# A change to a kernel

A Trainium2 kernel in raw Bass. Each change is traced through the code before it is run; then its result is given, and at the end why.

## The inputs

From the reference program:

~~~python
D_MODEL = 1024
BATCH = 1
SEQ = 256
DEPTH = 2
HEAD_DIM = 64
A_Q_HEADS = 8
A_KV_HEADS = 2
A_GROUP = A_Q_HEADS // A_KV_HEADS
WINDOW = 128
BLOCK = 128
ROPE_THETA = 500000.0
ROPE_DIM = HEAD_DIM // 4
A_WIDTH = A_Q_HEADS * HEAD_DIM
KV_WIDTH = A_KV_HEADS * HEAD_DIM
B_GROUPS = 8
B_GROUP_DIM = 64
B_WIDTH = B_GROUPS * B_GROUP_DIM
CHUNK = 128
EVEN_IN_WIDTH = A_WIDTH + 2 * KV_WIDTH + 2 * B_WIDTH
EVEN_MIX_WIDTH = A_WIDTH + B_WIDTH
POOL_WINDOWS = (2, 4, 8, 16)
POOL_GROUPS = len(POOL_WINDOWS)
POOL_WIDTH = D_MODEL
POOL_GROUP_DIM = POOL_WIDTH // POOL_GROUPS
MEM_LEN = 256
X_HEADS = 4
X_HEAD_DIM = D_MODEL // X_HEADS
N_EXPERTS = 16
N_EXPERT_GROUPS = 4
EXPERTS_PER_GROUP = N_EXPERTS // N_EXPERT_GROUPS
TOP_K = 2
D_EXPERT = D_MODEL // 2
ALPHA = (2.0 * DEPTH) ** 0.25
BETA = (8.0 * DEPTH) ** -0.25
LN_EPS = 1e-5
GRID_W = 64
CTX_LEN = 256
N_MIXERS = 3
Q_BLOCK = 128
ROPE_BASE = 10000.0
NORM_EPS = 1e-6
DIFF_DH = 64
DIFF_HEADS = D_MODEL // (2 * DIFF_DH)
def setup_inputs(seed=0):
    out = dict(first_inputs(seed))
    for name, value in second_inputs(seed + 1).items():
        if name != "x":
            out[name + "_2"] = value
    return out
def setup_inputs(seed=0):
    import zlib
    import numpy as np
    out = dict(_drawn_inputs(seed))
    spreads = {}
    factors = {'l0_sinks': 8.0,
     'l0_sgu_ln_b': 5.392,
     'ada_b_2': 3.25,
     'norm1_g_2': 8.0,
     'norm2_g_2': 6.848,
     'diff_q_norm_2': 8.0,
     'diff_k_norm_2': 8.0,
     'diff_lambda_q1_2': 64.0,
     'diff_lambda_k1_2': 64.0,
     'diff_lambda_q2_2': 8.0,
     'diff_lambda_k2_2': 8.0,
     'diff_subln_2': 8.0,
     'gqa_q_norm_2': 8.0,
     'gqa_k_norm_2': 8.0}
    for name, (base, spread) in spreads.items():
        noise = np.random.default_rng([zlib.crc32(name.encode()), seed]).standard_normal(out[name].shape)
        drawn = base * np.exp(spread * noise) if base else spread * noise
        out[name] = jnp.asarray(drawn.astype(out[name].dtype))
    for name, factor in factors.items():
        out[name] = (out[name] * factor).astype(out[name].dtype)
    return out
~~~

## The kernel

This version passes the check below. Parts that the changes do not touch are left out, as marked.

~~~python
from contextlib import ExitStack
import math
import numpy as np
import concourse.bass as bass
from concourse import mybir
F32 = mybir.dt.float32
F32R = mybir.dt.float32r
I32 = mybir.dt.int32
ACT = mybir.ActivationFunctionType
ALU = mybir.AluOpType
AXX = mybir.AxisListType.X
P = 128
TOK = 256
NT = TOK // P
D = 1024
KC = D // P
TILE = 2048
RAW, RING = 4, 3
# ... lines 19 to 22 left out
LN_EPS, RMS_EPS = 1e-5, 1e-6
# ... lines 24 to 31 left out
G_DQ, G_DK, G_GQ, G_GK, G_COLS = 0, 1, 2, 3, 4
# ... lines 33 to 55 left out
SEQUENCE = []
# ... lines 57 to 82 left out
    def get(self, name):
        return self.n.get(name, 0)
    def add(self, name, k=1):
        self.n[name] = self.get(name) + k
    def at(self, name, offset=0):
# ... lines 88 to 102 left out
def build(nc, A, out):
    ctx = ExitStack()
    with ctx:
# ... lines 106 to 117 left out
        X = sb("X", [P, NT, D])
# ... lines 119 to 122 left out
        with nc.sbuf_tensor("he_plain", [P, 4, 512], F32) as he_plain:
            PX = he_plain
        he_hi = sb("he_hi", [P, 4, TOK], F32R)
        he_lo = sb("he_lo", [P, 4, TOK], F32R)
        H = sb("H", [P, NT, 2048])
        KT = sb("KT", [P, KC, 512])
        V = sb("V", [P, 4, D])
        QT = sb("QT", [P, KC, TOK])
        PB = sb("PB", [P, 4, 512])
# ... lines 132 to 157 left out
        mv = sb("mv", [P, NT, 2])
        ms = sb("ms", [P, 6])
# ... lines 160 to 162 left out
        hs = sb("hs", [P, 3, 32])
        rt = sb("rt", [P, 12, NT, N_EXP])
        route = sb("route", [1, 1], I32)
        PS = ctx.enter_context(nc.psum_tensor("PS", [P, 8, 512], F32))
# ... lines 167 to 171 left out
        wb_full, wb_freed = sem("wb_full"), sem("wb_freed")
# ... lines 173 to 179 left out
        stat_ready = sem("stat_ready")
# ... lines 181 to 187 left out
        prm_used = sem("prm_used")
# ... lines 189 to 191 left out
        head_copied, head_summed, head_root = sem("head_copied"), sem("head_summed"), sem("head_root")
# ... lines 193 to 206 left out
        PBf = PB[:, :, :].rearrange("p a b -> p (a b)")
# ... lines 208 to 221 left out
        HL, HC = H[:, :, 0:D], H[:, :, D:2 * D]
# ... lines 223 to 290 left out
        gqa_in, gqa_out = A["gqa_w_in_2"][0], A["gqa_w_out_2"][0]
# ... lines 292 to 315 left out
        for _, n, rows in mod_parts:
# ... lines 317 to 320 left out
        def _(sp):
            c = Count()
            def slot_wait(s):
                if RAW <= s < RAW + len(SEQUENCE):
                    kind, at = SEQUENCE[s - RAW]
                    sp.wait_ge(ada_used if kind == "ada" else lo_done, at + 1)
# ... lines 327 to 331 left out
            def mods_until(end):
                while c.get("ada") < end:
# ... lines 334 to 336 left out
                    rows = ada[layer].rearrange("(i r) (g w) -> i (r g) w", r=32, g=4)
                    sp.dma_start(raw[:, s % RAW, 0:MOD_COLS], rows[i]).then_inc(raw_landed[s % RAW], 16)
# ... lines 339 to 354 left out
            def cols256(w, n0):
                def pieces(t):
                    v = t.rearrange("p (k n) -> p k n", n=256)
                    s = w[:, n0:n0 + 256].rearrange("(k p) n -> p k n", p=P)
                    return [(v[:, 4 * j:4 * j + 4, :], s[:, 4 * j:4 * j + 4, :]) for j in range(2)]
                load(pieces)
# ... lines 361 to 395 left out
            def moe(layer):
# ... lines 397 to 400 left out
                def load_expert(rows):
# ... lines 402 to 411 left out
                    sp.dma_start(moe_slot(at, layer), rows).then_inc(moe_landed[slot], 16)
# ... lines 413 to 437 left out
            def gemm(w, n0, n1):
                for n in range(n0, n1, 512):
                    cols512(w, n)
# ... lines 441 to 443 left out
            sp.dma_start(X[:, :, :], A["x"][0].rearrange("(t p) d -> p t d", p=P)).then_inc(input_landed, 16)
# ... lines 445 to 447 left out
            for layer in range(2):
# ... lines 449 to 452 left out
                else:
                    cols512(A["l1_w_in"], 0)
                    modulation_columns(0)
                    sp.dma_start(HL, A["ctx_2"][0].rearrange("(t p) d -> p t d", p=P)).then_inc(x_landed, 16)
                    cols512(A["l1_w_in"], 512)
                    for _, n, rows in mod_parts:
                        sp.dma_start(mod_sums[1][rows, :], bias[1, n]).then_inc(bias_landed, 16)
# ... lines 460 to 462 left out
                gemm(A[f"l{layer}_w_out"], 0, D)
                if layer == 1:
                    by256(A["l1_xkv"], 0, D)
                gemm(A[f"l{layer}_xkv"], D, 2 * D)
                by256(A[f"l{layer}_xq"], 0, D)
                gemm(A[f"l{layer}_xo"], 0, D)
# ... lines 469 to 474 left out
            gemm(diff_in, 2 * D, 3 * D)
            gemm(diff_out, 0, D)
            by256(diff_in, D, 2 * D)
# ... lines 478 to 485 stand in the diff
            gemm(gqa_out, 0, D)
            ffn(1)
            assert c.get("tile") == TOTAL
            sp.wait_ge(result_ready, 1)
            sp.dma_start(out[0].rearrange("(t p) d -> p t d", p=P), X[:, :, :]).then_inc(out_done, 16)
# ... lines 491 to 517 left out
        def _(pe):
            c = Count()
            def mods(end):
                if 0 == c.get("ada") < end:
                    pe.wait_ge(wb_freed, 7)
# ... lines 523 to 540 left out
            def wb_wait():
                if c.get("wb") >= 3:
                    pe.wait_ge(wb_freed, c.at("wb", -2 if c.get("wb") < WB_FIRST else -3))
# ... lines 544 to 556 left out
            def at_wait():
                pe.wait_ge(wb_freed, c.at("wb"))
# ... lines 559 to 561 left out
            def to_at(src, wait=True):
                for t in range(NT):
                    transpose_src()
                    for h in range(2):
                        bank = wb_wait()
                        for j in range(4):
                            k = 4 * h + j
                            ins = pe.transpose(bank[:, j * P:(j + 1) * P], src[:, t, k * P:(k + 1) * P], ident[:, :])
                        ins.then_inc(wb_full, 1)
                if wait:
                    at_wait()
            def gemm(groups, width=512, at=0, by_rows=False):
                x_hi, x_lo = ats[at]
                for group in range(groups):
                    pair = y_wait()
                    tiles = width * KC // TILE
                    for h in range(tiles):
                        hi, lo = tile_wait()
                        nk = KC // tiles
                        rows_apart = by_rows and group == groups - 1 and h == tiles - 1
                        order = [(kk, t) for t in range(NT) for kk in range(nk)] if rows_apart else \
                            [(kk, t) for kk in range(nk) for t in range(NT)]
                        for kk, t in order:
                            k = h * nk + kk
                            ins = parts(PS[:, 2 * pair + t, 0:width],
                                        x_hi[:, k, t * P:(t + 1) * P], x_lo[:, k, t * P:(t + 1) * P],
                                        hi[:, kk * width:(kk + 1) * width], lo[:, kk * width:(kk + 1) * width],
                                        k == 0, k == KC - 1)
                            if rows_apart and (kk, t) == (nk - 1, 0):
                                ins.then_inc(rows_full, 1)
                        tile_end(ins)
            def gemm_t(tiles, at=0, own_bank=None):
                x_hi, x_lo = ats[at]
                for _ in range(tiles):
                    bank = wb_wait() if own_bank is None else own_bank
# ... lines 597 to 603 left out
            def heads_t(k_tiles, q_tiles, wide, turned, at=0, odd=0):
                freed, free = c.get("wb"), c.get("y")
                def sums(j):
                    c.add("head")
                    if j == 0:
                        pe.wait_ge(y_freed, free)
                    pe.wait_ge(head_copied, c.get("head"))
                    if j >= 2:
                        pe.wait_ge(wb_freed, freed + j - 1)
                    if j < k_tiles:
                        ins = pe.matmul(head_bank(j + odd, 0), ones[wide][:, :], head_squares[j % 2], start=True, stop=True)
                    else:
                        per = 1 if wide else 2
                        own = ones[wide][:, 0:1] if wide else ones[wide][:, 0:P:64]
                        for b in range(2):
                            for t in range(NT):
                                c0 = t * 16 + (2 * (j - k_tiles) + b) * per
                                ins = pe.matmul(q_bank(k_tiles)[:, c0:c0 + per], head_squares[j % 2][:, b * TOK + t * P:b * TOK + (t + 1) * P],
                                                own, start=True, stop=True)
                    if turned:
                        ins = pe.matmul(head_bank(j, 1), swap[wide][:, :], head_rows[j % 2], start=True, stop=True)
                    ins.then_inc(head_summed, 1)
                tiles = k_tiles + q_tiles
                for j in range(tiles):
                    gemm_t(1, at)
                    if j:
                        sums(j - 1)
                sums(tiles - 1)
# ... lines 632 to 650 left out
            def gated(n_f, at=0, between=None, late=None, last=None, by_rows=False):
# ... lines 652 to 690 left out
                if between is not None:
                    to_at(between, wait=False)
# ... lines 693 to 701 left out
                if last is not None:
                    to_at(last, wait=False)
                dn(False, True)
            def attention(n, kind, scores, n_chunks, pv, fill=None, queries_last=False):
                pe.wait_ge(y_freed, c.get("y"))
                queries_done = c.get("wb")
                if not queries_last:
                    pe.wait_ge(wb_freed, queries_done)
# ... lines 710 to 722 left out
                for it in range(n + 4):
                    if it < n:
                        for g in range(2 if kind == "diff" else 1):
                            bank = wb_wait()
                            scores(it, g, bank).then_inc(wb_full, 1)
                    if queries_last and it == 2:
                        pe.wait_ge(wb_freed, queries_done)
                    if 0 <= it - 3 < n:
                        transposed(it - 3)
                    if 0 <= it - 4 < n:
                        pe.wait_ge(t_freed, base + it - 3)
# ... lines 734 to 757 left out
            def columns(layer):
                pe.wait_ge(mod_in, 32 * (layer + 1))
                bank = wb_wait()
                pe.transpose(bank[:, 0:96], mod_staged[layer], ident[0:96, 0:96]).then_inc(wb_full, 1)
                c.add("wb", layer)
# ... lines 763 to 771 left out
            def diff_attention(path):
                nk = TOK * (1 + path)
                def scores(i, m, bank):
                    t, h = divmod(i, 8)
                    r = slice(64 * m, 64 * m + 64)
                    return pe.matmul(bank[:, 0:nk], QT[r, h, t * P:(t + 1) * P], KT[r, h, 0:nk], start=True, stop=True)
                state = {}
                def pv(i):
# ... lines 780 to 782 left out
                    for kc in range(nk // P):
                        ins = pe.matmul(state["bank"][:, (h % 4) * P:(h % 4 + 1) * P], PT[:, i % 2, kc, 0:P],
                                        V[:, kc, h * P:(h + 1) * P], start=kc == 0, stop=kc == nk // P - 1)
                    if h % 4 == 3:
                        ins.then_inc(o_full, 1)
# ... lines 788 to 797 stand in the diff
                gemm(1)
                to_at(HC, wait=False)
                gemm(1)
                at_wait()
                gemm(1, at=1)
                tables(0)
                gemm(1, at=1)
                heads_t(4, 4, 0, True)
                to_at(HL, wait=False)
                diff_attention(1)
# ... lines 808 to 815 stand in the diff
                    mods(45)
                    at_wait()
                    gemm_t(4)
                gemm(2)
                mods((20, 52)[layer])
                to_at(X, wait=False)
# ... lines 822 to 824 left out
                def scores(i, _, bank):
                    h, t = divmod(i, 2)
                    for j in range(2):
                        ins = pe.matmul(bank[:, 0:TOK], QT[:, 2 * h + j, t * P:(t + 1) * P], KT[:, 2 * h + j, 0:TOK],
# ... lines 829 to 844 left out
            def moe(layer):
                mods(MOD_TILES * layer + 31)
                to_at(X, wait=False)
# ... lines 848 to 871 left out
                pe.wait_ge(wb_freed, c.get("wb"))
# ... lines 873 to 1025 left out
            for layer in range(2):
                if layer == 0:
# ... lines 1028 to 1040 left out
                    def scores(i, _, bank):
                        t, h = divmod(i, 8)
                        r = slice(64 * (h % 2), 64 * (h % 2) + 64)
                        nk = (t + 1) * P
# ... lines 1045 to 1061 left out
                    def fill(it):
                        if it < 12:
                            mods(6 + (it + 1) // 4)
                        if it % 4 == 1 and it < 16:
                            if it > 1:
                                pe.wait_ge(fill_freed, it // 4)
                            gemm_t(1, own_bank=fill_bank)
                    to_at(mem_rows, wait=False)
# ... lines 1070 to 1088 left out
                else:
                    mods(34)
                    to_at(X, wait=False)
# ... lines 1092 to 1096 left out
                    to_at(HL, wait=False)
# ... lines 1098 to 1119 left out
                    tile_end(ins)
                    mods(40)
                    at_wait()
                gemm(2, at=1 - layer)
# ... lines 1124 to 1130 stand in the diff
            def scores(i, _, bank):
                h, t = divmod(i, 2)
                return pe.matmul(bank, QT[:, h, t * P:(t + 1) * P], KT[:, h // 4, :], start=True, stop=True)
            state = {}
# ... lines 1135 to 1152 left out
        def _(act):
            c = Count()
            c.n["limit"] = MOE_AT[0]
            def split():
# ... lines 1157 to 1160 left out
                act.wait_ge(raw_landed[s % RAW], use if i is None else i * (32 * LOOP_TILES // RAW) + use)
                if n >= RING:
                    used = n - RING + 1
                    act.wait_ge(tile_used, used if i is None else i * LOOP_TILES + used)
# ... lines 1165 to 1172 left out
            def tiles(n):
                for _ in range(n):
                    c.add("tile")
                    ahead()
# ... lines 1177 to 1184 left out
            def prm():
                n = c.get("prm")
                ahead()
                if n:
                    act.wait_ge(prm_used, n)
# ... lines 1190 to 1196 left out
            def stat():
                ahead()
                c.add("stat")
                act.wait_ge(stat_ready, c.get("stat"))
            def root(ap):
                stat()
                nc.scalar.activation(ap, ap, ACT.Sqrt).then_inc(stat_done, 1)
            def hi_of(dst, src):
                nc.scalar.activation(dst, src, ACT.Copy).then_inc(hi_evac, 1)
            def to_at(affine=None, at=0):
                for t in range(NT):
                    for h in range(2):
                        dst = ats[at][0][:, 4 * h:4 * h + 4, t * P:(t + 1) * P]
                        if affine is not None and h:
                            full()
                            b = bank().rearrange("p (k t) -> p k t", k=4)
                            tmp = PBf[:, (2 * t + 1) * 512:(2 * t + 2) * 512].rearrange("p (k t) -> p k t", k=4)
                            for k in range(4):
                                ins = nc.scalar.activation(tmp[:, k, :], b[:, k, :], ACT.Identity, scale=affA[:, 4 + k:5 + k],
                                                           bias=affine[:, 4 + k:5 + k])
                            ins.then_inc(act_step, 1)
                            c.add("own")
                            act.wait_ge(act_step, 1 + c.get("own"))
                            hi_of(dst, tmp)
                        elif affine is not None:
                            ahead()
                            bank()
                            c.add("full")
                            c.add("aff")
                            act.wait_ge(aff_ready, c.get("aff"))
                            hi_of(dst, PBf[:, 2 * t * 512:(2 * t + 1) * 512].rearrange("p (k t) -> p k t", k=4))
                        else:
                            full()
                            hi_of(dst, bank().rearrange("p (k t) -> p k t", k=4))
# ... lines 1231 to 1233 left out
            def gated(n_f, between=None, late=None, last=None):
                def gu():
# ... lines 1236 to 1241 left out
                    act.wait_ge(wb_freed, c.at("wb"))
# ... lines 1243 to 1270 left out
            def attention(n, s_groups, nk, kind, scale, o_at=None, evac=None, chunks=None, fill=None):
                def e(i):
# ... lines 1273 to 1276 left out
                    for g in range(s_groups):
# ... lines 1278 to 1284 left out
                        else:
                            ins = nc.scalar.activation(p, b[:, 0:w], ACT.Exp, bias=s[:, 0:1], accum_out=s[:, 1:2],
                                                       scale=scale if scale is not None else q_column(kind, i, g))
# ... lines 1288 to 1311 left out
            def experts_gathered(layer):
                g = gs[layer]
                def outputs(p):
                    act.wait_ge(g["used"], down_at(p) + 4)
                    nc.scalar.activation(o_parts[0].rearrange("p (m n) -> p m n", m=2), PS[:, 6:8, :], ACT.Identity,
                                         scale=st[:, p % 2, 0:1]).then_inc(g["o_hi"], 1)
# ... lines 1318 to 1344 left out
            def o_bank():
                b = PS[:, 2 * (c.get("y") % 2), :]
                c.add("y")
                return b
# ... lines 1349 to 1357 stand in the diff
                    nc.scalar.activation(ms[:, 2 + t:3 + t], ms[:, t:t + 1], ACT.Sqrt, scale=1.0 / D, bias=ms[:, 4:5])\
                        .then_inc(stat_done, 1)
            for dst, src in loads[:N_COLIN]:
# ... lines 1361 to 1367 left out
            c.n["limit"] = 1
            prm()
            to_at()
            c.n["limit"] = MOE_AT[0]
            def mod_to_dram(layer):
                act.wait_ge(mod_ready, 3 * (layer + 1))
                for cnd, n, rows in mod_parts:
                    act.dma_start(mods_grid[cnd, layer, n], mod_sums[layer][rows, :]).then_inc(mod_out, 16)
            def heads_t(k_tiles, q_tiles, wide, turned, odd=0):
                freed, first = c.get("wb"), c.get("head")
                act.wait_ge(wb_freed, freed)
                def rooted(j):
                    act.wait_ge(head_summed, first + j + 1)
                    if j >= 2:
                        act.wait_ge(wb_freed, freed + j - 1)
                    nc.scalar.activation(head_rstd[j % 2], head_bank(j + odd, 0), ACT.Sqrt, scale=1.0 / (64, P)[wide],
                                         bias=ms[:, 4:5]).then_inc(head_root, 1)
                ahead()
                for j in range(k_tiles + q_tiles):
                    c.add("tile")
                    act.wait_ge(tile_used, c.get("tile"))
                    if j >= 2:
                        act.wait_ge(head_summed, first + j - 1)
                    b = bank()
                    ins = nc.scalar.activation(head_squares[j % 2], b, ACT.Square)
                    if turned:
                        ins = nc.scalar.activation(head_rows[j % 2], b, ACT.Copy)
                    ins.then_inc(head_copied, 1)
                    if 0 < j <= k_tiles:
                        rooted(j - 1)
                    ahead()
                if not q_tiles:
                    rooted(k_tiles - 1)
                c.add("head", k_tiles + q_tiles)
                if q_tiles:
                    act.wait_ge(head_summed, c.get("head"))
                    n = q_tiles * (4, 2)[wide]
                    nc.scalar.activation(q_scale[:, :, 0:n], q_bank(k_tiles)[:, 0:NT * 16].rearrange("p (t h) -> p t h", t=NT)[:, :, 0:n],
                                         ACT.Sqrt, scale=1.0 / (64, P)[wide], bias=ms[:, 4:5]).then_inc(head_root, 1)
            def diff_attention(path):
                nk = TOK * (1 + path)
                attention(16, 2, lambda i: nk, "diff", None, chunks=lambda i: nk // P)
                c.add("y", 4)
                c.add("o", 4)
                for t in range(NT):
                    root(hs[:, 1, 0:8])
# ... lines 1414 to 1428 stand in the diff
                to_at(at=1)
                act.dma_start(XC, A["ctx_2"][0].rearrange("(t p) d -> p t d", p=P)).then_inc(x_landed, 16)
                tiles(2)
# ... lines 1432 to 1436 left out
                rms(XC)
                prm()
                heads_t(4, 4, 0, True)
                to_at(shifts(1, 0, 1), 1)
                diff_attention(1)
                def late():
                    c.add("wb", 4)
                    tiles(4)
                    rms()
                    prm()
                def context_rows():
                    act.wait_ge(he_ready, c.get("gu"))
                    to_at(shifts(1, 1, 0), 1)
                    act.wait_ge(wb_freed, c.get("wb"))
                    prm()
                gated(F_FFN // P, to_at, late, lambda: to_at(shifts(0, 0, 1)))
                c.add("y", 4)
# ... lines 1454 to 1462 stand in the diff
            for layer in range(2):
                if layer == 0:
                    c.add("y", 4)
                    stat()
# ... lines 1467 to 1475 left out
                    for t in range(NT):
                        stat()
                        nc.scalar.activation(H[:, t, 768:1792], H[:, t, 768:1792], ACT.Gelu_apprx_tanh).then_inc(stat_done, 1)
# ... lines 1479 to 1484 stand in the diff
                            j = it // 4
                            nc.scalar.activation(KT[:, 2 * j:2 * j + 2, 0:TOK], fill_bank.rearrange("p (k t) -> p k t", k=2), ACT.Copy)\
                                .then_inc(fill_freed, 1)
                            ahead()
                    attention(16, 1, lambda i: (i // 8 + 1) * P, "sink", 1.0,
                              o_at=lambda i: i % 8 == 7, chunks=lambda i: i // 8 + 1,
# ... lines 1491 to 1498 stand in the diff
                        hi_of(at2_hi[:, 4:8, t * P:(t + 1) * P], bank().rearrange("p (k q) -> p k q", k=4))
                else:
                    to_at()
                    plain(3)
                    act.wait_ge(x_landed, 32)
                    rms(HL)
                    stat()
                    nc.scalar.activation(lam[:, 0:2], lam[:, 0:2], ACT.Exp).then_inc(stat_done, 1)
                    tiles(2)
                    to_at(shifts(1, 0, 0), 1)
# ... lines 1509 to 1543 left out
                norm()
# ... lines 1545 to 1547 left out
                stat()
# ... lines 1549 to 1553 left out
                mod_to_dram(layer)
                act.wait_ge(route_ready, layer + 1)
                most = act.value_load(route[0:1, 0:1], min_val=0, max_val=TOK)
                with act.If(most <= SLOTS):
# ... lines 1558 to 1571 stand in the diff
            plain(1)
            heads_t(1, 4, 1, True)
# ... lines 1574 to 1581 stand in the diff
            gated(F_FFN // P)
        @block.vector
        def _(dve):
            c = Count()
            def D1(ins):
                ins.then_inc(dve_step, 1)
                c.add("step")
                dve.wait_ge(dve_step, c.get("step"))
            def freed(ins):
                ins.then_inc(wb_freed, 1)
                dve.wait_ge(wb_freed, c.at("wb"))
# ... lines 1593 to 1608 left out
            def done():
                c.add("done")
                dve.wait_ge(stat_done, c.get("done"))
            def ask(ins):
                ins.then_inc(stat_ready, 1)
                c.add("ask")
                dve.wait_ge(stat_ready, c.get("ask"))
# ... lines 1616 to 1619 left out
            def tiles(n):
                c.add("tile", n)
                dve.wait_ge(tile_used, c.get("tile"))
            def ybank(pair, t):
                return PS[:, 2 * (pair % 2) + t, :]
            def to_at(A8=None, B8=None, at=0):
# ... lines 1626 to 1628 left out
                def scale(j):
# ... lines 1630 to 1646 left out
                def lo(j):
# ... lines 1648 to 1650 left out
                    lo_of(ats[at][1][sl], banks[j], ats[at][0][sl]).then_inc(wb_freed, 1)
                    dve.wait_ge(wb_freed, freed_before + j + 1)
# ... lines 1653 to 1657 left out
            def prm_wait():
                n = c.get("prm")
                need = sum(sum(len(s) if isinstance(s, tuple) else 1 for _, s in prm_loads[j]) for j in range(n + 1))
                dve.wait_ge(prm_landed, 16 * need)
                c.add("prm")
            def rows_apart():
                c.add("rows")
                dve.wait_ge(rows_full, c.get("rows"))
            def residual_norm(per_pair, signal=True, between=None, banks_first=False, by_rows=False):
                first = c.get("y")
                def add(p, t):
                    x = X[:, t, p * 512:(p + 1) * 512]
                    ins = dve.scalar_tensor_tensor(x, x, ALPHA, ybank(first + p, t), ALU.mult, ALU.add)
                    if t == NT - 1:
                        y_done(ins)
                    else:
                        D1(ins)
# ... lines 1675 to 1681 left out
                def scale(t):
# ... lines 1683 to 1707 left out
                prm_wait()
# ... lines 1709 to 1723 left out
                dve.tensor_copy(mv[:, 0, 0:1], mv[:, 0, 1:2]).then_inc(prm_used, 1)
            def residual_late():
                prm_wait()
# ... lines 1727 to 1737 left out
                dve.tensor_copy(mv[:, 0, 0:1], mv[:, 0, 1:2]).then_inc(prm_used, 1)
            def residual_gate(per_pair, to_rms=True, rows=X, scratch=PBf, by_rows=False):
                prm_wait()
# ... lines 1741 to 1743 left out
                for j in range(len(order) + 1):
# ... lines 1745 to 1766 left out
                    if j:
# ... lines 1768 to 1771 left out
                        if p == 1 and to_rms:
                            ins.then_inc(stat_ready, 1)
# ... lines 1774 to 1778 left out
                dve.tensor_copy(mv[:, 1, 0:1], mv[:, 1, 1:2]).then_inc(prm_used, 1)
# ... lines 1780 to 1804 left out
            def settled():
                dve.wait_ge(dve_step, c.get("step"))
                dve.wait_ge(stat_ready, c.get("ask"))
                dve.wait_ge(y_freed, c.get("y"))
            def head_norm(n, dh, at, gain, signal=False, first=0, nt=NT):
                v = H[:, first:first + nt, at:at + n * dh].rearrange("p t (h d) -> p t h d", h=n)
                sq = PBf[:, 0:nt * n * dh].rearrange("p (t h d) -> p t h d", t=nt, h=n)
# ... lines 1812 to 1821 left out
            def heads_t(k_dsts, q_dsts, gain, wide, turned):
                first, freed_before = c.get("head"), c.get("wb")
                for j, dst in enumerate(k_dsts + q_dsts):
                    if j:
                        dve.wait_ge(wb_freed, freed_before + j)
                    b = bank().rearrange("p (b t) -> p b t", b=2)
                    own = gain if j < len(k_dsts) else gain - 1
                    if j < len(k_dsts):
                        c.add("root")
                        dve.wait_ge(head_root, c.get("root"))
# ... lines 1832 to 1835 left out
                    if turned:
# ... lines 1837 to 1841 left out
                        if j < len(k_dsts):
                            D1(dve.tensor_tensor(terms[0], terms[0], terms[1], ALU.add))
                            dve.tensor_tensor(dst, terms[0], rstd, ALU.mult).then_inc(wb_freed, 1)
                        else:
                            dve.tensor_tensor(dst, terms[0], terms[1], ALU.add).then_inc(wb_freed, 1)
                    elif j < len(k_dsts):
                        dve.scalar_tensor_tensor(dst, b, gains[:, 0, own:own + 1], rstd, ALU.mult, ALU.mult).then_inc(wb_freed, 1)
                    else:
                        dve.tensor_scalar(dst, b, gains[:, 0, own:own + 1], None, ALU.mult).then_inc(wb_freed, 1)
                c.add("head", len(k_dsts + q_dsts))
                c.add("tile", len(k_dsts + q_dsts))
                if q_dsts:
                    c.add("root")
                    dve.wait_ge(head_root, c.get("root"))
# ... lines 1856 to 1858 left out
                dve.wait_ge(wb_freed, c.get("wb"))
            def tables(wide):
# ... lines 1861 to 1870 left out
                ins.then_inc(wb_freed, 2 - wide)
                dve.wait_ge(wb_freed, c.get("wb"))
# ... lines 1873 to 1877 left out
            def gated(n_f, between=None, late=None, last=None, by_rows=False):
# ... lines 1879 to 1897 left out
                if between is not None:
# ... lines 1899 to 1904 left out
                if late is not None:
                    late()
                for _ in range(1 + 4 * loops, steps):
                    step()
                if last is not None:
                    last()
# ... lines 1911 to 1917 stand in the diff
                    full()
                    first = wb_bank(c.get("wb"))
                    bank()
# ... lines 1921 to 1924 left out
                    D1(dve.tensor_reduce(pair[:, :, 3], PS[:, first:first + 2, 0:w], AXX, ALU.max))
                    dve.scalar_tensor_tensor(pair[:, :, 0], pair[:, :, 3], -1.0, q_scale[:, t, 2 * h:2 * h + 2], ALU.mult, ALU.mult)\
                        .then_inc(max_ready, 1)
                def m(i):
                    w = nk(i)
                    if kind == "diff":
                        both_maps(i)
                        return
                    for g in range(s_groups):
# ... lines 1934 to 1936 left out
                        if kind == "sink":
# ... lines 1938 to 1941 left out
                            dve.scalar_tensor_tensor(p, b[:, 0:w], 0.125, TAB[:, 256 - w:256], ALU.mult, ALU.add)\
                                .then_inc(wb_freed, 1)
                            dve.wait_ge(wb_freed, c.get("wb"))
# ... lines 1945 to 1951 left out
                def norm(i):
                    c.add("exp")
                    dve.wait_ge(exp_done, c.get("exp"))
                    w = nk(i)
                    if kind == "diff":
                        s0, s1 = st[:, (2 * i) % 8, :], st[:, (2 * i + 1) % 8, :]
                        p0, p1 = (probs(kind, i, w)[:, g, :] for g in range(2))
                        dve.reciprocal(s1[:, 2:3], s1[:, 1:2]).then_inc(wb_freed, 1)
                        dve.tensor_copy(head_sums[:, i % 8:i % 8 + 1], s0[:, 1:2]).then_inc(wb_freed, 1)
                        dve.wait_ge(wb_freed, c.get("wbn") + 2)
                        c.add("wbn", 2)
                        D1(dve.tensor_scalar(s1[:, 2:3], s1[:, 2:3], s0[:, 1:2], lam[:, 2:3], ALU.mult, ALU.mult))
                        dve.scalar_tensor_tensor(p0, p1, s1[:, 2:3], p0, ALU.mult, ALU.add).then_inc(p_ready, 1)
                        return
                    s = st[:, i % 8, :]
                    p = probs(kind, i, w)
                    if kind == "sink":
                        D1(dve.tensor_tensor(s[:, 1:2], s[:, 1:2], s[:, 2:3], ALU.add))
                        D1(dve.reciprocal(s[:, 3:4], s[:, 1:2]))
                    else:
                        dve.reciprocal(s[:, 3:4], s[:, 1:2]).then_inc(wb_freed, 1)
                        c.add("wbn")
                        dve.wait_ge(wb_freed, c.get("wbn"))
                    dve.tensor_scalar(p, p, s[:, 3:4], None, ALU.mult).then_inc(p_ready, 1)
                c.n["wbn"] = c.get("wb")
                for it in range(n + 4):
                    if it < n:
                        m(it)
                    if 0 <= it - 1 < n:
# ... lines 1981 to 1986 stand in the diff
                hi_wait()
                c.add("o")
                y_done(lo_of(dst_lo, b, dst_hi))
            for small in (hs[:, :, :], mv[:, :, :], lam[:, :]):
                D1(dve.memset(small, 0.0))
            D1(dve.memset(ms[:, 4:5], RMS_EPS))
            dve.wait_ge(colin_landed, 16 * N_COLIN)
            D1(dve.tensor_copy(select[0:32, 0:P].rearrange("p (r g) -> p r g", g=4),
                               ident[0:32, 0:32].unsqueeze(2).to_broadcast([32, 32, 4])))
            D1(dve.tensor_reduce(select[:, P:P + 4], ident[:, :].rearrange("p (r g) -> p g r", g=4), AXX, ALU.add))
# ... lines 1997 to 1999 left out
            for _ in range(NT):
                ready(dve.tensor_copy(hs[:, 0, 0:1], hs[:, 0, 0:1]))
# ... lines 2002 to 2013 left out
            def spread():
# ... lines 2015 to 2020 left out
                dve.tensor_tensor(spread_c[:, :, :].rearrange("p i (c g) -> p i c g", c=2), rep_c, own_g, ALU.mult)\
                    .then_inc(wb_freed, 2)
                dve.wait_ge(wb_freed, c.get("wb"))
            def columns(layer):
                full()
                ins = dve.tensor_copy(modcol[:, layer, :], bank()[:, 0:96])
                c.add("wb", layer)
                ins.then_inc(wb_freed, 1 + layer)
                dve.wait_ge(wb_freed, c.get("wb"))
            def head_gains():
# ... lines 2031 to 2033 left out
                dve.wait_ge(wb_freed, c.get("wb"))
# ... lines 2035 to 2044 left out
            def mod_sum(layer):
# ... lines 2046 to 2048 left out
                for n in range(3):
                    rows = slice(32 * n, 32 * n + 8)
                    dve.tensor_tensor(mod_sums[layer][rows, :], mod_sums[layer][rows, :], mod_bank[rows, :], ALU.add)\
                        .then_inc(mod_ready, 1)
            def diff_attention(path):
                nk = TOK * (1 + path)
                def o_evac(i):
# ... lines 2056 to 2060 left out
                    y_done(dve.tensor_tensor((HC, HL)[path][:, t, (h // 4) * 512:(h // 4 + 1) * 512].rearrange("p (h d) -> p h d", h=4),
                                             ybank(c.get("y"), 0).rearrange("p (h d) -> p h d", h=4),
                                             head_weights[:, own].unsqueeze(2).to_broadcast([P, 4, P]), ALU.mult))
                attention(16, 2, lambda i: nk, "diff", None, lambda i: i % 4 == 3, o_evac)
# ... lines 2065 to 2067 left out
            def context_and_latents():
                own_k, own_q = ([KT[:, 2 * j:2 * j + 2, path * TOK:(path + 1) * TOK] for j in range(4)] for path in range(2)), \
                    [QT[:, 2 * j:2 * j + 2, :] for j in range(4)]
                k_context, k_latents = own_k
                a, b8 = affine_of(0, 0, 0)
                rms_to_h()
# ... lines 2074 to 2083 stand in the diff
                    if n == 0:
                        to_at(at=1)
                settled()
                dve.wait_ge(tab_landed, 16 * 7)
                tables(0)
                dve.wait_ge(x_landed, 64)
                residual_gate(2, rows=XC)
                a, b8 = affine_of(1, 0, 1)
                rms_to_h(asked=True, rows=HL, src=XC)
                heads_t(k_latents, own_q, G_DK, 0, True)
# ... lines 2094 to 2100 left out
                gated(F_FFN // P, to_at, late, lambda: to_at(*state["latents"]))
                residual_gate(0, rows=XC, scratch=QTf)
                a, b8 = affine_of(1, 1, 0)
                rms_to_h(asked=True, rows=V[:, 2:4, :], src=XC)
# ... lines 2105 to 2115 stand in the diff
                    for _ in range(NT):
                        ready(dve.tensor_copy(hs[:, 0, 0:1], hs[:, 0, 0:1]))
                residual_norm(2, between=to_at if layer == 1 else None)
                if layer == 1:
                    for j in range(4):
                        tiles(1)
                        freed(dve.tensor_copy(KT[:, 2 * j:2 * j + 2, 0:TOK], bank().rearrange("p (k t) -> p k t", k=2)))
# ... lines 2123 to 2129 left out
                def o_evac(i):
# ... lines 2131 to 2144 left out
            def router(layer):
# ... lines 2146 to 2156 left out
                dve.wait_ge(wb_freed, c.get("wb"))
# ... lines 2158 to 2184 left out
                dve.wait_ge(wb_freed, c.get("wb"))
                D1(dve.tensor_scalar(R(9), R(9), -1.0, None, ALU.add))
                dve.tensor_copy(route[0:1, 0:1], rt[0:1, 0, 0, 0:1]).then_inc(route_ready, 1)
            def experts_gathered(layer):
# ... lines 2189 to 2197 left out
                def outputs(p):
                    dve.wait_ge(g["o_hi"], p + 1)
                    dve.scalar_tensor_tensor(o_parts[1].rearrange("p (m n) -> p m n", m=2), PS[:, 6:8, :], st[:, p % 2, 0:1],
                                             o_parts[0].bitcast(F32).rearrange("p (m n) -> p m n", m=2),
                                             ALU.mult, ALU.subtract).then_inc(g["o_ready"], 1)
# ... lines 2203 to 2253 left out
            for layer in range(2):
# ... lines 2255 to 2262 left out
                if layer == 0:
# ... lines 2264 to 2304 left out
                    for t in range(NT):
                        ask(dve.tensor_copy(hs[:, 0, 0:1], hs[:, 0, 0:1]))
                    for t in range(NT):
                        cols_out(QT[:, 0:4, t * P:(t + 1) * P])
                        cols_out(KT[:, 0:2, TOK + t * P:TOK + (t + 1) * P])
                    dve.wait_ge(x_landed, 16)
                    for _ in range(NT):
                        ready(dve.tensor_copy(hs[:, 0, 0:1], hs[:, 0, 0:1]))
                    to_at()
# ... lines 2314 to 2339 stand in the diff
                        sq = PBf[:, t * 512:(t + 1) * 512].rearrange("p (g c) -> p g c", g=8)
                        freed(dve.tensor_tensor(sq, b, col[:, C_SGUB:C_SGUB + 8].unsqueeze(2).to_broadcast([P, 8, 64]), ALU.add))
                        dve.wait_ge(wb_freed, c.get("wb"))
                        ready(dve.tensor_tensor(H[:, t, 768:1280], H[:, t, 768:1280], PBf[:, t * 512:(t + 1) * 512], ALU.mult))
# ... lines 2344 to 2382 left out
            def o_evac(i):
# ... lines 2384 to 2392 left out
            dve.tensor_copy(hs[:, 0, 0:1], hs[:, 0, 0:1]).then_inc(result_ready, 1)
# ... lines 2394 to 2441 left out
~~~

## The check

Each version is built for the chip and then run in the instruction-level simulator with its race detector on. The run must end, and the outputs must be finite and agree with the reference within bounds. A version can fail by a data race, a semaphore race, a deadlock, NaN or inf, wrong values, a read of memory that it has not written, or a refusal by the build. The simulator fills memory that was never written with NaN and refuses most reads of bytes that still belong to an earlier tile. The race detector takes semaphore waits and drains, with what follows from them, as order. Queue order serves between TensorE's matmuls and transposes, except in the row-tile case below; on another engine it does not order a compute instruction's write after an earlier compute instruction's read, whatever the distance. It also counts as data races, when nothing orders them, two engines on one PSUM bank and 32-partition quadrant, reads included; two matmuls from different row tiles of one tiling mode into one bank and quadrant; and two Pool instructions in which different Q7 cores both read or both write the same 16 partitions, the cores being counted from each operand's start partition. A wait on an engine's compute instruction covers its earlier compute instructions. Most reads of SBUF or PSUM bytes last written under another tensor's name are refused, padding included.

## Change 1, to the kernel above

~~~diff
--- before.py
+++ after.py
@@ -478,8 +478,8 @@
             by256(diff_in, 0, D)
             ffn(0, lambda: gemm(diff_out, 0, D))
             ffn(0)
+            cols256(gqa_in, D + 256)
             cols256(gqa_in, D)
-            cols256(gqa_in, D + 256)
             cols256(gqa_in, D + 256)
             cols256(gqa_in, D)
             by256(gqa_in, 0, D)
@@ -788,10 +788,9 @@
                 attention(16, "diff", scores, lambda i: nk // P, pv, queries_last=True)
             def context_and_latents():
                 gemm(2, at=1)
-                heads_t(4, 0, 0, False, at=1)
+                columns(1)
                 to_at(HL, wait=False)
-                columns(1)
-                heads_t(0, 4, 0, False, at=1)
+                heads_t(4, 4, 0, False, at=1)
                 diff_attention(0)
                 pe.wait_ge(y_freed, c.get("y"))
                 at_wait()
@@ -808,8 +807,9 @@
                 gated(F_FFN // P, at=1, between=HL, late=2, last=HL)
                 at_wait()
                 gated(F_FFN // P, between=V[:, 2:4, :], by_rows=True)
+                gemm(1, 256, at=1)
+                to_at(HL, wait=False)
                 heads_t(1, 0, 1, False, at=1, odd=1)
-                gemm(1, 256, at=1)
             def cross(layer):
                 if layer == 1:
                     to_at(H, wait=False)
@@ -1124,7 +1124,7 @@
                 cross(layer)
                 moe(layer)
             context_and_latents()
-            to_at(HL)
+            pe.wait_ge(wb_freed, c.get("wb") - 1)
             gemm(1, 256)
             tables(1)
             heads_t(1, 4, 1, True)
@@ -1349,9 +1349,15 @@
             def shifts(cnd, layer, norm):
                 first = cnd * 48 + 24 * norm
                 return modcol[:, layer, first:first + 8]
-            def rms(rows=X):
+            def rms(rows=X, early=False):
+                if early:
+                    nc.scalar.activation(ms[:, 5:6], ms[:, 4:5], ACT.Sqrt)
                 for t in range(NT):
-                    stat()
+                    if early:
+                        c.add("stat")
+                        act.wait_ge(stat_ready, c.get("stat"))
+                    else:
+                        stat()
                     nc.scalar.activation(PTf[:, 0:D], rows[:, t, :], ACT.Square, accum_out=ms[:, t:t + 1]).then_inc(act_step, 1)
                     c.add("own")
                     act.wait_ge(act_step, 1 + c.get("own"))
@@ -1414,15 +1420,15 @@
             def context_and_latents():
                 act.dma_start(TAB[:, 0:256].rearrange("p (t c) -> p t c", t=NT),
                               A["c_ax64"].rearrange("(t p) c -> p t c", p=P)).then_inc(tab_landed, 16)
+                tiles(2)
                 rms()
                 prm()
                 c.add("y", 2)
-                tiles(4)
-                heads_t(4, 0, 0, False)
-                to_at(shifts(0, 0, 0))
+                tiles(2)
                 plain(1)
                 c.add("wb")
-                heads_t(0, 4, 0, False)
+                to_at(shifts(0, 0, 0))
+                heads_t(4, 4, 0, False)
                 diff_attention(0)
                 c.add("y", 2)
                 tiles(2)
@@ -1454,9 +1460,10 @@
                 rms(XC)
                 gated(F_FFN // P, context_rows)
                 rms()
-                heads_t(1, 0, 1, False, odd=1)
                 c.add("y", 1)
                 tiles(1)
+                to_at(shifts(0, 1, 0))
+                heads_t(1, 0, 1, False, odd=1)
             def norm():
                 for t in range(NT):
                     root(mv[:, t, 0:1])
@@ -1479,6 +1486,8 @@
                     plain(4)
                     to_at()
                     def fill(it):
+                        if it in (1, 9):
+                            root(hs[:, 1, 0:8])
                         if it % 4 == 2 and it < 16:
                             c.add("tile")
                             act.wait_ge(tile_used, c.get("tile"))
@@ -1491,8 +1500,6 @@
                               evac=lambda i: (at2_hi[:, 0:4, (i // 8) * P:(i // 8 + 1) * P],
                                               PS[:, 0, :].rearrange("p (k q) -> p k q", k=4)), fill=fill)
                     c.add("y", 2)
-                    for t in range(NT):
-                        root(hs[:, 1, 0:8])
                     plain(2)
                     for t in range(NT):
                         full()
@@ -1558,14 +1565,16 @@
                     experts_gathered(layer)
                 with act.Else():
                     experts_all(layer)
+                nc.scalar.activation(ms[:, 5:6], ms[:, 4:5], ACT.Sqrt)
                 assert c.get("tile") == c.get("split") == c.get("limit")
+                c.add("limit", 2)
+                c.add("y", 2)
+                root(mv[:, 0, 0:1])
                 c.n["limit"] = (MOE_AT[1], TOTAL)[layer]
-                c.add("y", 2)
-                norm()
+                root(mv[:, 1, 0:1])
             context_and_latents()
             act.dma_start(TAB[:, :].rearrange("p (t c) -> p t c", t=NT),
                           A["c_ax128"].rearrange("(t p) c -> p t c", p=P)).then_inc(tab_landed, 16)
-            to_at(shifts(0, 1, 0))
             c.add("y", 1)
             prm()
             tiles(1)
@@ -1574,8 +1583,9 @@
             attention(16, 1, lambda i: 512, "gqa", None, o_at=lambda i: i % 4 == 3, chunks=lambda i: 4,
                       evac=lambda i: (at_hi[:, 2 * (i // 4):2 * (i // 4) + 2, :], o_bank().rearrange("p (k q) -> p k q", k=2)))
             c.add("y", 2)
-            tiles(4)
-            rms()
+            tiles(3)
+            c.add("tile")
+            rms(early=True)
             prm()
             to_at(shifts(0, 1, 1))
             c.add("y", 2)
@@ -1911,7 +1921,7 @@
                 if not by_rows:
                     c.add("tile")
                     dve.wait_ge(tile_used, c.get("tile"))
-            def attention(n, s_groups, nk, kind, scale, o_at, o_evac):
+            def attention(n, s_groups, nk, kind, scale, o_at, o_evac, fill=None):
                 t0 = c.get("t")
                 def both_maps(i):
                     w = nk(i)
@@ -1981,6 +1991,8 @@
                         norm(it - 1)
                     if 0 <= it - 4 < n and o_at(it - 4):
                         o_evac(it - 4)
+                    if fill is not None:
+                        fill(it)
                 c.add("t", n)
             def o_split(dst_hi, dst_lo, k, own_bank=None):
                 b = (ybank(c.get("y"), 0) if own_bank is None else own_bank).rearrange("p (k q) -> p k q", k=k)
@@ -2074,10 +2086,9 @@
                 for n in range(2):
                     y_to([V[:, u, n * 512:(n + 1) * 512] for u in range(NT)])
                 settled()
-                heads_t(k_context, [], G_DK, 0, False)
+                columns(1)
                 to_at(a, b8)
-                columns(1)
-                heads_t([], own_q, G_DK, 0, False)
+                heads_t(k_context, own_q, G_DK, 0, False)
                 diff_attention(0)
                 for n in range(2):
                     y_to([V[:, 2 + u, n * 512:(n + 1) * 512] for u in range(NT)])
@@ -2105,11 +2116,11 @@
                 gated(F_FFN // P, lambda: to_at(a, b8, 1), by_rows=True)
                 state["last"] = affine_of(0, 1, 0)
                 residual_gate(0, scratch=QTf, by_rows=True)
-                heads_t([KT[:, 0:2, 0:TOK]], [], G_GK, 1, False)
                 rms_to_h(asked=True)
                 y_to([V[:, t, 0:256] for t in range(NT)], 256, 1)
                 settled()
                 to_at(*state["last"])
+                heads_t([KT[:, 0:2, 0:TOK]], [], G_GK, 1, False)
             def cross(layer):
                 if layer == 1:
                     dve.wait_ge(x_landed, 48)
@@ -2314,26 +2325,34 @@
                     def o_evac(i):
                         t = i // 8
                         o_split(at2_hi[:, 0:4, t * P:(t + 1) * P], at2_lo[:, 0:4, t * P:(t + 1) * P], 4, PS[:, 0, :])
-                    attention(16, 1, lambda i: (i // 8 + 1) * P, "sink", 1.0, lambda i: i % 8 == 7, o_evac)
-                    c.add("tile", 4)
-                    done()
-                    done()
-                    prm_wait()
-                    for t in range(NT):
+                    def gate_norm(it):
+                        if it not in (1, 5, 9, 13):
+                            return
+                        t = it // 8
                         v = H[:, t, 1280:1792].rearrange("p (g c) -> p g c", g=8)
-                        sq = PBf[:, 0:512].rearrange("p (g c) -> p g c", g=8)
-                        D1(dve.tensor_reduce(hs[:, 0, 0:8], v, AXX, ALU.add))
-                        D1(dve.tensor_scalar(hs[:, 0, 0:8], hs[:, 0, 0:8], 1.0 / 64, None, ALU.mult))
-                        D1(dve.tensor_tensor(v, v, hs[:, 0, 0:8].unsqueeze(2).to_broadcast([P, 8, 64]), ALU.subtract))
-                        D1(dve.tensor_tensor(sq, v, v, ALU.mult))
-                        D1(dve.tensor_reduce(hs[:, 2, 0:8], sq, AXX, ALU.add))
-                        ask(dve.tensor_scalar(hs[:, 1, 0:8], hs[:, 2, 0:8], 1.0 / 64, LN_EPS, ALU.mult, ALU.add))
+                        sq = PX[:, 0, :].rearrange("p (g c) -> p g c", g=8)
+                        if it % 8 == 1:
+                            if t == 0:
+                                done()
+                                done()
+                            D1(dve.tensor_reduce(hs[:, 0, 0:8], v, AXX, ALU.add))
+                            D1(dve.tensor_scalar(hs[:, 0, 0:8], hs[:, 0, 0:8], 1.0 / 64, None, ALU.mult))
+                            D1(dve.tensor_tensor(v, v, hs[:, 0, 0:8].unsqueeze(2).to_broadcast([P, 8, 64]), ALU.subtract))
+                            D1(dve.tensor_tensor(sq, v, v, ALU.mult))
+                            D1(dve.tensor_reduce(hs[:, 2, 0:8], sq, AXX, ALU.add))
+                            ask(dve.tensor_scalar(hs[:, 1, 0:8], hs[:, 2, 0:8], 1.0 / 64, LN_EPS, ALU.mult, ALU.add))
+                            return
                         done()
+                        if t == 0:
+                            prm_wait()
                         D1(dve.reciprocal(hs[:, 2, 0:8], hs[:, 1, 0:8]))
                         D1(dve.tensor_tensor(v, v, hs[:, 2, 0:8].unsqueeze(2).to_broadcast([P, 8, 64]), ALU.mult))
                         D1(dve.tensor_tensor(H[:, t, 1280:1792], H[:, t, 1280:1792], PRM[:, 0, 0:512], ALU.mult))
                         ready(dve.tensor_tensor(H[:, t, 1280:1792], H[:, t, 1280:1792], PRM[:, 0, 512:1024], ALU.add))
-                    dve.tensor_copy(mv[:, 0, 0:1], mv[:, 0, 1:2]).then_inc(prm_used, 1)
+                        if t == 1:
+                            dve.tensor_copy(mv[:, 0, 0:1], mv[:, 0, 1:2]).then_inc(prm_used, 1)
+                    attention(16, 1, lambda i: (i // 8 + 1) * P, "sink", 1.0, lambda i: i % 8 == 7, o_evac, gate_norm)
+                    c.add("tile", 4)
                     for t in range(NT):
                         full()
                         b = bank().rearrange("p (g c) -> p g c", g=8)
~~~

### Trace

1. Hunks in order.
- SP: the two context `gqa_in` loads swap, giving D+256, D, D+256, D.
- PE `context_and_latents`: `columns(1)` moves first, and two `heads_t` calls merge into `heads_t(4, 4, ...)`.
- PE tail: `gemm(1, 256, at=1)`, then `to_at(HL)`, then `heads_t(1, 0, 1, False, at=1, odd=1)`.
- PE main: `to_at(HL)` becomes a wait on `wb_freed` at `c.get("wb") - 1`.
- ACT `rms(early)`: a dummy Sqrt into `ms[:, 5:6]`, and no `ahead()`.
- ACT mirrors: tiles split 2+2, merged heads, `to_at(shifts(0, 1, 0))` before the gqa heads.
- ACT layer 0: `root(hs[:, 1, 0:8])` moves into `fill` at it 1 and 9.
- ACT after the MoE: a dummy Sqrt, limit +2, two roots.
- ACT end: `tiles(3)`, `c.add("tile")`, `rms(early=True)`.
- DVE: `attention` gains `fill`; merged heads; the gqa heads move last; `gate_norm` runs inside attention with its scratch in `PX`.

2. Does the SP swap match the consumers? Width 256 times KC 8 is 2048, one tile. Context V now takes D+256 and context K takes D. Latent V then takes D+256 and latent K takes D. The roles match.

3. Does the merged diff head section agree across engines? On wb, PE takes `columns` (one bank, count 2), `to_at` 4, then heads 8. ACT does `plain(1)`, `c.add("wb")`, `to_at`, then 8 heads. DVE does `columns(1)`, `to_at(a, b8)`, then heads with K then Q. SP still loads `by256(diff_in, D, 2 * D)` and then `by256(diff_in, 0, D)`. Heads read at 1 while `to_at` fills at 0. ACT `tiles(2)` plus `tiles(2)` still covers four gemm tiles. The counts agree.

4. Can gate_norm deadlock? DVE at it=1 runs m(1) and norm(0), where norm(0) needs only exp 0. It then asks. ACT fill(1) runs the root, and DVE `done()` at it=5 follows. It=9 and it=13 repeat this for t=1. The two Gelu increments are still taken first by two `done()` calls. Attention runs 20 trips, so it=13 is reached and `prm_used` rises once. `prm_wait` needs a load issued by ACT. In the old order it preceded the first `ask`, while ACT had only the roots after attention, so the load was issued no later than attention. No cycle appears.

5. Is `PX` free there? It is `he_plain`, 8 KiB, released before `he_hi` and `he_lo` of 4 KiB each. DVE writes `sq` by `tensor_tensor(sq, v, v, ...)` before the reduce reads it, so the name rule holds. The body of `probs` is left out, so a sink probability in `PX` cannot be excluded. Sink rows are at most 256 wide and eight fit in `PB`, which makes a clash unlikely.
`hs[:, 1]` is rewritten at it=9 only after the `done()` at it=5.

6. Are the dummy Sqrts sound? `ms` has six columns and column 4 holds RMS_EPS from a DVE memset at the start. Column 5 is not read in the printed lines. The writes to it lie far apart with many ACT-DVE round trips between them.

7. Do the limit changes starve the ring? After the MoE, tile == split == N. The limit N+2 lets tiles N and N+1 be split, needing `tile_used` of N-2 and N-1, both already met. The final `tiles(3)` at T+3 allows n up to T+5, because `used = n - RING + 1`. The fourth gemm tile is T+3, so it is split before `rms(early=True)` waits. `prm()` calls `ahead()` later. This closes.

8. The gqa context heads. Let Y0 be the y count before the context V gemm.
Old PE order: heads, gemm at Y0, `to_at(HL)` with a full `wb_freed` wait, then gemm at Y0+1.
New PE order: gemm at Y0, `to_at`, heads, wait on wb-1, gemm at Y0+1.
Within `heads_t`, `sums(0)` waits `y_freed` at `free`, then `head_copied`, and writes `head_bank(j + odd, 0)` = `head_bank(1, 0)`. It then increments `head_summed`. ACT `rooted(0)` reads that bank in the Sqrt and increments `head_root`. DVE waits `head_root` and only then raises the head's `wb_freed`.

9. Does the new wait cover that ACT read? With W the wb count before `to_at`, the four transposes reach W+4 and the head reaches W+5. PE waits for W+4. DVE raises W+4 in `to_at(*state["last"])`, before its own `heads_t`. So the wait leaves the root uncovered. The old `to_at(HL)` ended in `at_wait()`, which covered all wb uses, heads included.

10. Does any other wait before the latent gemm cover it? `y_wait` concerns y counts, and DVE freed the context V pair before `to_at`. For `tile_wait`, with context V as tile T and the head as T+1, latent V is T+2. ACT may split T+2 once c.tile is T, and in `heads_t` its last `ahead()` comes before `rooted(k_tiles - 1)`. The high half is therefore ready without the root. The bodies of `y_wait` and `tile_wait` are left out, but their printed ACT and DVE counterparts give no edge from `head_root`.

11. Do the banks meet? `ybank` gives `PS[:, 2 * (pair % 2) + t, :]`, so the y pairs are banks 0-1 and 2-3. The definition of `head_bank` is left out. `sums` waits on `y_freed` before its first write, which places it in those four banks. In the passing order the context gemm at Y0 followed the head matmul directly, and by the reasoning of step 10 nothing ordered it after the root. So `head_bank(1, 0)` had to lie outside pair Y0 % 2, which is what `odd=1` secures. The other pair is (Y0+1) % 2.
The changed order leaves `odd=1` while the next gemm is now at Y0+1. It writes both banks of that pair, `PS[:, 2 * pair + t, 0:256]` for t = 0 and 1, all quadrants. One of them is the bank ACT's Sqrt reads.

12. Would the hardware rule excuse this? The Trainium skill's PSUM page says TensorE writing and ScalarE reading one bank and quadrant together raises a collision, and asks for a semaphore guard by bank. PE queue order does not cover an ACT read. The suspicion stands: the read and the latent gemm's write are unordered.

13. Remaining place: the later `heads_t(1, 4, 1, True)` waits on a new `head_copied`, an ACT instruction behind the root, so it is covered. `tables(1)` comes after the gemm and gives no help.

14. Weighing. Tile order, counters and the moved norm close, apart from the hidden body of `probs`. The one fault met is the latent V gemm against ACT's root read of `head_bank(1, 0)`, uncovered by the wait at wb-1. It rests on the inferred place of `head_bank`, supported by the `y_freed` wait and by the role of `odd`. The race detector should report it whatever the timing, so a data race on a PSUM bank is forecast.

Verdict before the run: it fails with a data race (chance of passing: 24 in 100).

### Result

The version failed with a data race.

~~~text
PsumBankConflict: PSUM bank conflict (core 0): Activation READ(PS) and the earlier PE WRITE(PS) both use PSUM bank 2, partitions 0-31, and nothing orders them: the earlier instruction is PE instruction #7936 and engine Activation is only synchronized with PE instructions through #7927.
Prior Instruction I-12383 :  PE Matmult out=[dt.float32@PS_set+1024:[[4096, 128], [1, 256]]] in=[dt.float32r@w_hi_set+4352:[[6144, 128], [1, 256]], dt.float32r@at_lo_set+256:[[2048, 128], [1, 128]]] start_tensor_calc=False stop_tensor_calc=False tile_size=(128, 128) tile_position=(0, 0) 
Current Instruction I-15614 : ACT Activation wait:S[head_summed]>=17 out=[dt.float32@PT_set:[[2048, 128], [1, 512]]] in=[dt.float32@PS_set+1024:[[4096, 128], [1, 512]], dt.float32@ms_set+4:[[6, 128], [1, 1]], 0.0078125, 0] func=ActivationFunctionType.Sqrt  update:S[head_root]++1
~~~

## Trying a fix

Steps 9 to 11 found this fault. The ACT Sqrt waiting on `head_summed` 17 is `rooted(0)`, and bank 2 is `head_bank(1, 0)`. The PE write from `at_lo` is the latent `gemm(1, 256)`. The repair gives this head the other pair, in both engines' calls.

~~~diff
--- before.py
+++ after.py
@@ -810,5 +810,5 @@
                 gemm(1, 256, at=1)
                 to_at(HL, wait=False)
-                heads_t(1, 0, 1, False, at=1, odd=1)
+                heads_t(1, 0, 1, False, at=1)
             def cross(layer):
                 if layer == 1:
@@ -1464,5 +1464,5 @@
                 tiles(1)
                 to_at(shifts(0, 1, 0))
-                heads_t(1, 0, 1, False, odd=1)
+                heads_t(1, 0, 1, False)
             def norm():
                 for t in range(NT):
~~~

With `odd` at 0 the head sum likely takes bank 0, in the context gemm's pair. That gemm now comes first, and `sums(0)` waits on `y_freed` for its evacuation. The latent gemm keeps banks 2 and 3. The next head section's `head_copied` wait covers the Sqrt before bank 0 is reused. No count changes. The left-out `head_bank` and a hidden fault in the last attention or `rms(early=True)` remain risks, which look small. Chance of passing: 85 in 100.

The patched version passed the check.

The run confirms that moving this one head sum, on PE and ACT together, removes the only failure shown; the patched version was not run on a chip. It cures the fault, since the two accesses no longer share a bank, and adds no wait. The change keeps its order and its relaxed wait, and nothing is given up. The message shows only that `head_bank(1, 0)` is bank 2; that the sum now takes bank 0 rests on the left-out `head_bank`. No other printed call passes `odd`.

## Why change 1 failed

The deciding rule is the check's: two engines on one PSUM bank and 32-partition quadrant, reads included, are a data race when nothing orders them; the Trainium skill's PSUM page says of the chip that TensorE writing and ScalarE reading one bank and quadrant at once raise `PSUM_COLLISION` and can corrupt the read. Before the change, `to_at(HL)` waited for every wb use before the latent gemm, and `odd=1` kept the root off the context gemm's pair.

On a chip. Nothing in the failing version prevents the overlap (not run).

The trace in hindsight. Steps 9, 10 and 11 hold and decided the case: the wait stops one count short of the head, no other edge was found, and the next gemm takes the head's pair. The place of `head_bank` was inferred from `odd=1` and the `y_freed` wait, and the message bears it out. Steps 4, 5, 7 and 10 also leaned on left-out bodies (`prm`, `probs`, `ahead`, `y_wait`, `tile_wait`). The loads that step 3 quotes feed the latent heads; those of the merged context heads stand in left-out lines, and the change does not touch them. The pass of the patched version, which alters only `odd`, settles for the simulator the doubts about `PX` in step 5, the norm order in step 4 and the ring in step 7.

To carry over. When matmul groups are reordered around a side sum in PSUM or a wait between them is relaxed, recompute which banks the next group writes. Where it shares a bank and quadrant with the sum, a wait must still cover the other engine's read of that sum; where it does not, as in the patched version, that read needs no wait before the group.
